# A change to a kernel

A Trainium2 kernel in raw Bass. Each change is traced through the code before it is run; then its result is given, and at the end why.

## The inputs

From the reference program:

~~~python
D_MODEL = 1024
BATCH = 1
SEQ = 256
DEPTH = 2
A_HEADS = 4
A_DK = 64
A_DV = 64
B_HEADS = 8
B_GROUPS = 2
B_HPG = B_HEADS // B_GROUPS
B_DH = 64
C_HEADS = 4
C_DH = 64
MIX_WIDTH = A_HEADS * A_DV + B_HEADS * B_DH + C_HEADS * C_DH
D_FF = 4 * D_MODEL
ROPE_THETA = 500000.0
ROT_DIM = B_DH // 4
EPS = 1e-6
NEG_BIG = -1e30
POS_BIG = 1e30
TINY = 1e-30
HGRN_CHUNK = 64
CMP_BLOCK = 32
CMP_STRIDE = 16
CMP_HIDDEN = 128
SEL_BLOCK = 64
SEL_TOPK = 16
WINDOW = 512
NSA_QBLOCK = 64
FOX_QBLOCK = 128
IN_SPLIT = (
    A_HEADS * A_DK, A_HEADS * A_DK, A_HEADS * A_DV, A_HEADS * A_DV,
    B_HEADS * B_DH,
    B_GROUPS * B_DH, B_GROUPS * B_DH,
    B_GROUPS * B_DH, B_GROUPS * B_DH,
    B_GROUPS * B_DH, B_GROUPS * B_DH,
    3 * B_HEADS,
    C_HEADS * C_DH, C_HEADS * C_DH, C_HEADS * C_DH, C_HEADS,
)
IN_WIDTH = sum(IN_SPLIT)
CTX_LEN = 256
GRID_W = 64
HALF = 0.5
D_FF_2 = 2816
N_ADA = 9
CONV_CH = 384
CONV_K = 31
N_HEADS = 8
Q_LORA = 384
KV_LORA = 256
QK_NOPE = 64
def setup_inputs(seed=0):
    out = dict(first_inputs(seed))
    for name, value in second_inputs(seed + 1).items():
        if name != "x":
            out[name + "_2"] = value
    return out
def setup_inputs(seed=0):
    import zlib
    import numpy as np
    out = dict(_drawn_inputs(seed))
    spreads = {}
    factors = {'norm1_g': 2.701,
     'hgrn_lb_logits': 4.128,
     'hgrn_onorm_g': 7.458,
     'nsa_qn_g': 8.0,
     'nsa_kn_g': 8.0,
     'nsa_cmp_pos': 8.0,
     'fox_qn_g': 8.0,
     'fox_kn_g': 8.0,
     'fox_fb': 54.104,
     'ctx_2': 8.0,
     'c_ctx_2': 3.484,
     'b_ada_2': 5.036,
     'g_ffn1_2': 8.0,
     'g_mix_2': 8.0,
     'b_dw_2': 63.257,
     'ln_g_conv_2': 64.0,
     'ln_b_conv_2': 64.0,
     'b_pw_conv_2': 50.68,
     'g_qnorm_2': 8.0,
     'w_uq_2': 4.855,
     'g_kvnorm_2': 8.0,
     'b_fourier_2': 57.067,
     'b_bgate_2': 41.358,
     'g_ffn2_2': 8.0,
     'g_final_2': 7.745}
    for name, (base, spread) in spreads.items():
        noise = np.random.default_rng([zlib.crc32(name.encode()), seed]).standard_normal(out[name].shape)
        drawn = base * np.exp(spread * noise) if base else spread * noise
        out[name] = jnp.asarray(drawn.astype(out[name].dtype))
    for name, factor in factors.items():
        out[name] = (out[name] * factor).astype(out[name].dtype)
    return out
~~~

## The kernel

This version passes the check below. Parts that the changes do not touch are left out, as marked.

~~~python
from contextlib import ExitStack
import itertools
import numpy as np
import concourse.bass as bass
from concourse import mybir
F32 = mybir.dt.float32
U32 = mybir.dt.uint32
F32R = mybir.dt.float32r
BF16 = mybir.dt.bfloat16
ALU = mybir.AluOpType
ACT = mybir.ActivationFunctionType
AX_X = mybir.AxisListType.X
P = 128
D = 1024
KT = D // P
T = 256
TT = T // P
DEPTH = 2
# ... lines 19 to 24 left out
N_CMP = 15
# ... lines 26 to 33 left out
CT = 3
QH = 8
# ... lines 36 to 45 left out
        self.chunk, self.group, self.n, self.tiles, self.cpg = chunk, group, n, tiles, len(tiles)
# ... lines 47 to 50 left out
        self.pattern, self.chunk, self.times, self.at = pattern, chunk, times, at
class Group:
    def __init__(self, m, at, i, per):
        self.m, self.at, self.i, self.per = m, at, i, per
class Unit:
    def __init__(self, kind, tt, h=0, g=0, j=0, first=False, last=False):
        self.kind, self.tt, self.h, self.g, self.j = kind, tt, h, g, j
        self.first, self.last = first, last
SLOTS = 4
SLOT_TILES = 8
# ... lines 61 to 72 left out
ADA_FROM = [0] + list(itertools.accumulate(ADA_QUADS))
# ... lines 74 to 113 left out
PLAN = stream_plan()
def period(chunks):
    return next(n for n in range(2, 2 * SLOTS + 1, 2) if n * chunks % SLOTS == 0)
def segments():
    out, seen, pos = [], {}, 0
    for lin in PLAN.values():
# ... lines 120 to 137 left out
    at, out = 0, {}
# ... lines 139 to 220 left out
        for name, (at, n) in at_of.items():
# ... lines 222 to 226 left out
def pack_params(a):
# ... lines 228 to 235 left out
    for l in range(DEPTH):
# ... lines 237 to 245 left out
        r = {"g1": chan(a["g_ffn1_2"][l]), "gm": chan(a["g_mix_2"][l]),
             "g2": chan(a["g_ffn2_2"][l]),
             "dw": a["w_dw_2"][l].T.reshape(CT, P, CONV_K).transpose(1, 0, 2),
# ... lines 249 to 255 left out
        for name, (at, n) in at_of.items():
# ... lines 257 to 270 left out
def pack_stream(a):
# ... lines 272 to 296 left out
    for l in range(DEPTH):
        w = a["w_in"][l]
        for lo, hi in ((256, 512), (0, 256), (1792, 1920), (2048, 2176), (1024, 1536), (2328, 2840),
                       (1536, 1792), (768, 1024)):
            halves(tiles(w[:, lo:hi]), 8)
        token_major = [tiles(np.concatenate([w[:, 2304:2328], w[:, 3096:3100]], 1))]
        token_major += [tiles(w[:, lo:hi]) for lo, hi in ((512, 768), (1920, 2048), (2176, 2304), (2840, 3096))]
# ... lines 304 to 325 left out
    for l in range(DEPTH):
# ... lines 327 to 333 left out
        uq = a["w_uq_2"][l].reshape(384, QH, QK)
        ukv = a["w_ukv_2"][l].reshape(256, QH, NOPE + 64)
        for r in range(ROPE_TILES):
            halves(tiles(uq[:, ROPES * r:ROPES * (r + 1), NOPE:].reshape(384, P)), 3)
        for h in range(0, QH, 2):
            halves(tiles(uq[:, h:h + 2, :NOPE].reshape(384, P)), 3)
        for h in range(0, QH, 2):
# ... lines 341 to 344 left out
        pw, four, om = (tiles(a[n][l]) for n in ("w_pw_conv_2", "w_fourier_2", "w_o_mla_2"))
        merging("mrg_conv", l, pw, gate[0:8])
        merging("mrg_four", l, four, gate[16:24])
# ... lines 348 to 353 left out
class Semaphores:
    def __init__(self, sem):
# ... lines 356 to 414 left out
        self.att_o = sem("att_o")
# ... lines 416 to 426 left out
        self.ln_out = sem("ln_out")
# ... lines 428 to 438 left out
        self.f_sb = sem("f_sb")
# ... lines 440 to 447 left out
        self.w_hi = sem("w_hi")
        self.w_lo = sem("w_lo")
        self.norm_value = sem("norm_value")
        self.norm_hi = sem("norm_hi")
        self.hid_lo = sem("hid_lo")
        self.split_normed = sem("split_normed")
        self.consts1 = sem("consts1")
# ... lines 455 to 460 stand in the diff
    with ExitStack() as stack:
        free = [-(-nc.sbuf_base // 32) * 32]
        def sb(name, shape, dt=F32):
            at = free[0]
            free[0] += -(-4 * int(np.prod(shape[1:])) // 32) * 32
            assert free[0] <= nc.sbuf_usable_end, name
            return nc.alloc_sbuf_tensor_at(name, shape, dt, offset=at)
        def sem(name):
            return stack.enter_context(nc.semaphore(name))
        ring_at = free[0]
        ring = [sb(f"ring{n}", [P, SLOT_TILES * P]) for n in range(SLOTS)]
        w_lo = [nc.alloc_sbuf_tensor_at(f"w_lo{n}", [P, SLOT_TILES * P], F32R, offset=ring_at + 4 * SLOT_TILES * P * n)
                for n in range(SLOTS)]
        w_hi = sb("w_hi", [P, SLOTS, SLOT_TILES * P], F32R)
# ... lines 475 to 479 left out
        work_at = free[0]
        work = sb("work", [P, 14336])
        up_hi = nc.alloc_sbuf_tensor_at("up_hi", [P, FF1, T], F32R, offset=hid_at)
        up_lo = nc.alloc_sbuf_tensor_at("up_lo", [P, FF1, T], F32R, offset=work_at + 4 * 4608)
        hid_hi = nc.alloc_sbuf_tensor_at("hid_hi", [P, FF2, 2 * T], F32R, offset=hid_at)
        hid_lo_a = nc.alloc_sbuf_tensor_at("hid_lo_a", [P, FF2 - 2, 2 * T], F32R, offset=work_at + 4 * 4096)
# ... lines 486 to 491 stand in the diff
        par0 = sb("par0", [P, PARAM_SETS[0][1]])
        par12 = sb("par12", [P, max(PARAM_SETS[1][1], PARAM_SETS[2][1])])
        mods = sb("mods", [P, DEPTH, 2 * 72])
        conds = sb("conds", [P, D])
        small = sb("small", [P, 404])
        sb("masks", [P, P])
        masks_at = free[0] - 4 * P
        mask_parts = nc.alloc_sbuf_tensor_at("mask_parts", [P, 2, P], BF16, offset=masks_at)
        ident_b, causal_b = mask_parts[:, 0, :], mask_parts[:, 1, :]
        sq = work[:, 4096:8192].rearrange("p (m t) -> p m t", t=2 * T)
        bank = [stack.enter_context(nc.psum_tensor(f"bank{b}", [P, 512], F32)) for b in range(8)]
# ... lines 503 to 516 left out
        limit = sum(x.n * x.cpg for x in PLAN.values()) if 2 in blocks else PLAN["ffn1", 0].chunk
# ... lines 518 to 530 left out
        HT = 2 * T
# ... lines 532 to 554 left out
        (mx, negmx, smu, rcp, lb, lb_t, lb_u, gate_b, lf, lx, ly, lz, qkg, hk, hv, kcn, kcb, krot, c_max, c_sum, c_rcp,
         eps_col, one_col) = carve(small, [4, 4, 4, 4, 4, 4, 4, 48, 8, 8, 8, 8, 10, 30, QH * N_CMP, 30, 30, 30, QH, QH,
                                           QH, 1, 1])
        gate = gate_b.rearrange("p (t c) -> p t c", t=TT)
        heads_n = QH * N_CMP
        own_b, c_sm, c_pt_b = carve(sm_b, [QH * DH, P, TT * P])
        own_v = own_b.rearrange("p (h d) -> p h d", h=QH)
# ... lines 562 to 567 left out
        cvo = hid[:, 18 * HT:21 * HT].rearrange("p (m t) -> p m t", t=HT)
        att = z[:, 0:4, :]
        four = z[:, 6:10, :]
# ... lines 571 to 573 left out
        cvq = f1_b[:, 0:CT * HT].rearrange("p (m t) -> p m t", t=HT)
# ... lines 575 to 579 left out
        cvp_b = v2_b[:, 0:CT * 2 * TP]
        cvp = cvp_b.rearrange("p (m s t) -> p m s t", m=CT, s=2)
        landed = [sem(f"landed{s}") for s in range(SLOTS)]
        used = [sem(f"used{s}") for s in range(SLOTS)]
        drained = [sem(f"drained{p}") for p in range(2)]
        s = Semaphores(sem)
        def turns(eng, lin, tail=0):
            per = period(lin.cpg)
# ... lines 588 to 590 left out
            if end - first // per < 2:
                for m in range(lin.n):
                    yield Group(m, m, 0, per)
                return
            for m in range(first):
                yield Group(m, m, 0, per)
            with eng.Fori(first // per, end) as i:
                for j in range(per):
                    yield Group(i * per + j, j, i, per)
            for m in range(end * per, lin.n):
                yield Group(m, m, 0, per)
        def turns_behind(eng, lin):
            per = period(lin.cpg)
            end = (lin.n - 2) // per
            looped = end - 1 >= 2
            for m in range(per if looped else lin.n):
                yield Group(m, m, 0, per), (Group(m - 1, m - 1, 0, per) if m else None)
            if looped:
                with eng.Fori(1, end) as i:
                    for j in range(per):
                        yield Group(i * per + j, j, i, per), Group(i * per + (j - 1), j - 1, i, per)
                for m in range(end * per, lin.n):
                    yield Group(m, m, 0, per), Group(m - 1, m - 1, 0, per)
            yield None, Group(lin.n - 1, lin.n - 1, 0, per)
        def slot_of(lin, g, c):
            return (lin.chunk + g.at * lin.cpg + c) % SLOTS
        def turn_of(lin, g, c):
            return (lin.chunk + g.at * lin.cpg + c) // SLOTS + g.i * (g.per * lin.cpg // SLOTS)
        def wait_weights(pe, lin, g, c):
            pe.wait_ge(landed[slot_of(lin, g, c)], (turn_of(lin, g, c) + 1) * 16)
        def split_number(lin, g, j):
            return lin.split0 + g.at * len(lin.split) + j + g.i * (g.per * len(lin.split))
        def split_high(act, lin, g, j):
            n_split = len(lin.split)
            at = Group(g.m, g.at + j // n_split, g.i, g.per)
            c = lin.split[j % n_split]
            slot = slot_of(lin, at, c)
            wait_weights(act, lin, at, c)
            w = lin.tiles[c] * P
            act.activation(w_hi[:, slot, 0:w], ring[slot][:, 0:w], ACT.Copy).then_inc(s.w_hi, 1)
        def wait_last(eng, lin):
            chunk = lin.chunk + (lin.n - 1) * lin.cpg + lin.own - 1
            eng.wait_ge(used[chunk % SLOTS], chunk // SLOTS + 1)
        def second_of(lin):
            if len(lin.split) > 1:
                return Group(0, 0, 0, period(lin.cpg)), lin.split[1]
            return Group(1, 1, 0, period(lin.cpg)), lin.split[0]
        def early_splits(split, eng, lin):
            for j in range(1, lin.early):
                split(eng, lin, Group(0, 0, 0, period(lin.cpg)), j)
        def split_low(eng, lin, g, j):
            n_split = len(lin.split)
            at = Group(g.m, g.at + j // n_split, g.i, g.per)
            c = lin.split[j % n_split]
            slot = slot_of(lin, at, c)
            number = split_number(lin, g, j)
            eng.wait_ge(s.w_hi, number + 1)
            w = lin.tiles[c] * P
            eng.tensor_tensor(w_lo[slot][:, 0:w], ring[slot][:, 0:w], w_hi[:, slot, 0:w].bitcast(F32),
                              ALU.subtract).then_inc(s.w_lo, 1)
        def first_split(split, eng, lin):
            split(eng, lin, Group(0, 0, 0, period(lin.cpg)), 0)
        def splits_ahead(split, eng, lin, g, following=None):
            for j in range(1, len(lin.split) + 1):
                split_ahead(split, eng, lin, g, j, following)
        def split_ahead(split, eng, lin, g, j, following=None):
# ... lines 657 to 665 left out
            elif following is not None and (at == 0 or at == 1 and not following.both_early and following.shift):
                split(eng, following, Group(0, 0, 0, period(following.cpg)), at)
        def wait_split(pe, lin, g, c):
            pe.wait_ge(s.w_lo, split_number(lin, g, lin.split.index(c)) + 1)
        def split_product(pe, lin, g, c, dst, wait_part, x_hi, x_lo, start=True, stop=True, order=None, by_row=False):
            wait_split(pe, lin, g, c)
            slot = slot_of(lin, g, c)
            order = order or range(lin.tiles[c])
            def low_pass(k):
                if g.at == 0:
                    wait_part(0, k)
                pe.matmul(dst, w_lo[slot][:, k * P:(k + 1) * P], x_hi(k), start=(start and k == order[0]), stop=False)
            def high_passes(k):
                high = w_hi[:, slot, k * P:(k + 1) * P]
                pe.matmul(dst, high, x_hi(k), start=False, stop=False)
                if g.at == 0:
                    wait_part(1, k)
                return pe.matmul(dst, high, x_lo(k), start=False, stop=(stop and k == order[-1]))
# ... lines 684 to 692 left out
            mm.then_inc(used[slot_of(lin, g, c)], 1)
# ... lines 694 to 697 left out
        def parity(lin, g):
            return (lin.group + g.at) % 2
        def wait_banks(pe, lin, g):
            before = (lin.group + g.at) // 2 + g.i * (g.per // 2)
            if not (isinstance(before, int) and before == 0):
                pe.wait_ge(drained[parity(lin, g)], before)
        def wait_products(eng, lin, g):
            c = lin.own - 1
            eng.wait_ge(used[slot_of(lin, g, c)], turn_of(lin, g, c) + 1)
# ... lines 707 to 736 left out
        def ada_pe(pe, l, t):
            for m in ada_started(l, t):
                h = [m < 4 * n for n in ADA_FROM[1:]].index(True)
                q, c = m // 4 - ADA_FROM[h], m % 4
                slot, turn = ada_chunk(m)
# ... lines 742 to 745 left out
                pe.wait_ge(landed[slot], (turn + 1) * 16)
# ... lines 747 to 754 left out
                mm.then_inc(used[slot], 1)
        def ada_act(act, l, t):
            for h in ada_done(l, t - 1):
                slot, turn = ada_chunk(4 * ADA_FROM[h + 1] - 1)
                act.wait_ge(used[slot], turn + 1)
# ... lines 760 to 762 left out
        def ada_dve(dve, l, t):
            for h in ada_done(l, t - 3):
# ... lines 765 to 768 left out
                for j in range(4):
                    src = ada_bank(h)[:, n * j:n * (j + 1)]
# ... lines 771 to 773 left out
        def row_dot(dve, lin, g, c, to):
            slot = slot_of(lin, g, c)
# ... lines 776 to 779 left out
            dve.scalar_tensor_tensor(out=ring[slot][:, :], in0=ring[slot][:, :], scalar=1.0, in1=crow[:, D:2 * D],
                                     op0=ALU.mult, op1=ALU.mult, accum_out=to[:, 1:2]).then_inc(used[slot], 1)
# ... lines 782 to 808 left out
        def norm_act(act, n, lin=None, before=None):
# ... lines 810 to 887 left out
        def unit_scores(pe, x):
# ... lines 889 to 898 left out
            for hh in range(2):
                rows = slice(hh * DH, hh * DH + DH)
                dst = half_scores(x, hh)[:, 0:x.keys]
# ... lines 902 to 906 left out
            for hh in range(2):
                dst = half_scores(x, hh)[:, 0:x.keys]
# ... lines 909 to 924 left out
        def unit_values(pe, x):
# ... lines 926 to 928 left out
            if x.first and x.o >= 1:
                pe.wait_ge(s.att_o, x.o)
# ... lines 931 to 954 left out
        def unit_max(dve, x):
# ... lines 956 to 958 left out
            if x.kind == "cmp":
                dst = c_sm[:, 0:heads_n].rearrange("p (h k) -> p h k", h=QH)
                pairs_of = c_sm[:, 0:heads_n].rearrange("p (m hh k) -> p m hh k", hh=2, k=N_CMP)
                for hh in range(2):
                    src = half_scores(x, hh)[:, 0:heads_n // 2].rearrange("p (m k) -> p m k", m=QH // 2)
# ... lines 964 to 969 left out
                dve.tensor_tensor(dst, dst, c_max.unsqueeze(2).broadcast_to([P, QH, N_CMP]),
                                  ALU.subtract).then_inc(s.att_m, 1)
# ... lines 972 to 1035 left out
        def unit_out(act, x):
# ... lines 1037 to 1040 left out
            act.activation(mixt[:, m, x.tt * P:(x.tt + 1) * P], bank[7][:, 0:P],
                           ACT.Copy).then_inc(s.att_o, 1)
        def attention_act(act, l, units):
            for n in range(len(units) + 2):
# ... lines 1045 to 1053 left out
                if n == len(units):
                    act.wait_ge(s.att_o, N_OUTS1 // DEPTH * (l + 1) - 2)
# ... lines 1056 to 1087 left out
        def hg_out_pe(pe, l):
            pe.wait_ge(s.hg_sc, (l + 1) * HG_STEPS)
            for kt in range(2):
                for hh in range(2):
                    rows, c0 = slice(hh * DH, hh * DH + DH), 128 + (2 * kt + hh) * DH
                    for tt in range(TT):
                        dst = bank[6][rows, kt * T + tt * P:kt * T + (tt + 1) * P]
# ... lines 1095 to 1127 left out
        def hg_grow_dve(dve, l, n):
# ... lines 1129 to 1147 left out
            else:
                dve.tensor_tensor(er, gr, mid, ALU.subtract).then_inc(s.hg_g, 1)
        def hg_decay_dve(dve, l, n):
# ... lines 1151 to 1153 left out
            if n == FAR:
                kl, ql = [t.rearrange("p (k h t) -> p k h t", k=2, h=2)[:, :, i, :] for t, i in ((kc, 0), (q8, 1))]
                eh = ee.rearrange("p (k h t) -> p k h t", k=2, h=2)
                dst = qk.rearrange("p (k h t) -> p k h t", k=2, h=2)
# ... lines 1158 to 1219 left out
        def mix_low(dve, l, part):
            rows = MIX_PARTS[part]
            dve.wait_ge(s.mix_hi, 3 * l + part + 1)
            dve.tensor_tensor(hn_lo[:, rows, 0:T], mixt[:, rows, :], hn_hi[:, rows, 0:T].bitcast(F32),
                              ALU.subtract).then_inc(s.mix_lo, 1)
        def input_product(pe, lin, g, c, dst, norm, w):
            def wait_part(part, k):
                if c == 0:
                    pe.wait_ge((s.norm_hi, s.split_normed)[part], KT * norm + k + 1)
            split_product(pe, lin, g, c, dst, wait_part, normed_hi(w), normed_lo(w))
        def first_pair(pe, lin, n, w):
            at = [(Group(0, 0, 0, period(lin.cpg)), 0), second_of(lin)]
            dst = [bank[2 * parity(lin, at[0][0])][:, 0:w]]
# ... lines 1233 to 1238 left out
            slot = [slot_of(lin, *at[c]) for c in range(2)]
            for c in range(2):
                pe.wait_ge(s.w_lo, lin.split0 + c + 1)
# ... lines 1242 to 1247 left out
            for c in range(2):
# ... lines 1249 to 1253 left out
                mm.then_inc(used[slot[c]], 1)
# ... lines 1255 to 1272 left out
        def compress_pe(pe, l, m, lin, g, c):
            which, part = divmod(m, 4)
            slot = slot_of(lin, g, c)
# ... lines 1276 to 1285 left out
            mm.then_inc(used[slot], 1)
# ... lines 1287 to 1290 left out
        def block1_pe(pe, l):
# ... lines 1292 to 1304 left out
            for m in range(lin.n):
# ... lines 1306 to 1316 left out
                mm.then_inc(used[slot_of(lin, g, 0)], 1)
# ... lines 1318 to 1382 left out
        def compress_row(act, l, which, lin, g, c):
            slot = slot_of(lin, g, c)
            act.wait_ge(used[slot], turn_of(lin, g, c) + 1)
            act.activation(cmp_row[:, which, :], bank[1 + 2 * which][:, 0:P], ACT.Copy).then_inc(s.cmp_row, 1)
        def block1_act(act, l):
# ... lines 1388 to 1439 left out
            src = bank[3][:, P:P + 2 * N_CMP].rearrange("p (g n) -> p g n", g=2)
# ... lines 1441 to 1459 left out
            act.wait_ge(s.att_o, N_OUTS1 // DEPTH * (l + 1))
# ... lines 1461 to 1491 left out
        def norm1_dve(dve, n, gain):
# ... lines 1493 to 1499 left out
            for k in range(KT):
                dve.wait_ge(s.norm_hi, KT * n + k + 1)
                dve.tensor_tensor(hn_lo[:, k, 0:T], sq[:, k, 0:T], hn_hi[:, k, 0:T].bitcast(F32),
                                  ALU.subtract).then_inc(s.split_normed, 1)
# ... lines 1504 to 1512 left out
        def add_to_residual(dve, lin, following, context=False, looped=True):
# ... lines 1514 to 1535 left out
        def bounds_dve(dve):
# ... lines 1537 to 1540 left out
            dve.tensor_tensor(lb[:, 2:4], b, lb_u[:, 0:2], ALU.subtract).then_inc(s.lb, 1)
# ... lines 1542 to 1566 left out
        def block1_dve(dve, l):
# ... lines 1568 to 1647 left out
            for g, prev in turns_behind(dve, lin):
                if g is not None:
                    splits_ahead(split_low, dve, lin, g, PLAN["down", l])
                if prev is not None:
# ... lines 1652 to 1655 left out
                    dve.tensor_tensor(up_lo[:, prev.m, :], tmp3[:, q, 0:T], up_hi[:, prev.m, :].bitcast(F32),
                                      ALU.subtract).then_inc(s.up_lo, 1)
# ... lines 1658 to 1667 left out
        def block1_pool(pool, l):
# ... lines 1669 to 1677 left out
            for w in range(2):
                wait_drained(pool, PLAN["in_t", l], 14 + w)
                for g in range(2):
                    rows = slice(g * DH, g * DH + DH)
                    for h in range(2):
                        src = proj[rows, 14 + w, 16 * h:16 * h + 16 * N_CMP].rearrange("p (n l) -> p l n", l=16)
# ... lines 1684 to 1688 left out
        def seqs(l):
            return 2 if l < DEPTH - 1 else 1
        def both(ap, w):
            return ap[:, 0:w].rearrange("p (s t) -> p s t", t=T)
        def units_block2(l):
            out = [Unit("lat", tt, h=h) for tt in range(TT) for h in range(QH)]
            if seqs(l) == 2:
                out += [Unit("ctx", TT + tt, h=2 * x) for tt in range(TT) for x in range(QH // 2)]
            u0 = N_UNITS1 + sum(len(units_block2(i)) for i in range(l))
            o0 = N_OUTS1 + sum(len(units_block2(i)) for i in range(l))
            v0 = N_VALUES1 + sum(len(units_block2(i)) for i in range(l))
            for n, x in enumerate(out):
                x.u, x.o, x.v = u0 + n, o0 + n, v0 + n
                x.heads = 1 if x.kind == "lat" else 2
                x.keys = 4 * P // x.heads
                x.key0 = 0 if x.kind == "lat" else T
            return out
# ... lines 1706 to 1718 left out
        def latent_values(pe, x):
            pe.wait_ge(s.att_c, x.u + 1)
            pe.wait_ge(s.att_o, x.o - 1 if x.heads == 1 else x.o)
            kt = 4 // x.heads
# ... lines 1723 to 1762 left out
        def latent_out(act, x):
            act.wait_ge(s.att_v, x.v + 1)
            rows = slice((x.h % 2) * DH, (x.h % 2) * DH + DH) if x.heads == 1 else slice(0, P)
            act.activation(att[rows, x.h // 2, x.tt * P:(x.tt + 1) * P], bank[7][rows, 0:P],
                           ACT.Copy).then_inc(s.att_o, 1)
# ... lines 1768 to 1808 left out
        def gated_add(dve, l, lin, which, w, following, w_next):
# ... lines 1810 to 1813 left out
            for g in turns(dve, lin, tail=2):
                if lin.cpg > lin.own:
# ... lines 1816 to 1862 left out
        def ffn_act(act, l, which):
# ... lines 1864 to 1869 left out
            for g, prev in turns_behind(act, lin):
                if g is not None:
                    split_ahead(split_high, act, lin, g, 1, out)
                if prev is not None:
                    q = parity(lin, prev)
                    act.wait_ge(used[slot_of(lin, prev, 0)], turn_of(lin, prev, 0) + 1)
                    act.activation(tmp2[:, q, 0:norm_width(n)], bank[2 * q][:, 0:norm_width(n)],
                                   ACT.Silu).then_inc(s.silu, 1)
                if g is not None:
                    split_ahead(split_high, act, lin, g, 2, out)
# ... lines 1880 to 1882 left out
            for g in turns(act, out, tail=2):
                splits_ahead(split_high, act, out, g, after_ffn(l, which))
# ... lines 1885 to 1888 left out
        def ffn_dve(dve, l, which):
# ... lines 1890 to 1894 left out
            for g, prev in turns_behind(dve, lin):
                if g is not None:
                    split_ahead(split_low, dve, lin, g, 1, out)
                if prev is not None:
# ... lines 1899 to 1904 left out
                    dve.tensor_copy(hid_hi[:, prev.m, 0:w], tmp3[:, q, 0:w])
                    dve.drain()
                    low = hid_low(prev.m) if isinstance(prev.m, int) else hid_lo_a[:, prev.m, :]
                    dve.tensor_tensor(low[:, 0:w], tmp3[:, q, 0:w], hid_hi[:, prev.m, 0:w].bitcast(F32),
                                      ALU.subtract).then_inc(s.hid_lo, 1)
                if g is not None:
                    split_ahead(split_low, dve, lin, g, 2, out)
                    if lin.cpg > lin.own:
# ... lines 1913 to 1918 left out
        def fourier_steps(l):
            first = [(1, c, tt, gp) for c in range(seqs(l)) for tt in range(TT) for gp in range(2)]
            steps = first + [(2, g, 0, 0) for g in range(G4)]
            u0 = sum(len(fourier_steps(i)) for i in range(l))
            return [(u0 + n,) + x for n, x in enumerate(steps)]
        def latent_means(pe, l):
            w = seqs(l) * T
# ... lines 1926 to 1932 left out
        def fourier_pe(pe, l):
            wait_all_drained(pe, PLAN["lat_in", l])
            for n, (u, stage, a, tt, gp) in enumerate(fourier_steps(l)):
# ... lines 1936 to 1938 left out
                if u >= 2:
                    pe.wait_ge(s.f_sb, u - 1)
# ... lines 1941 to 1945 left out
                else:
                    if a == 0:
                        pe.wait_ge(s.f_sb, u)
                    for c in range(seqs(l)):
# ... lines 1950 to 1955 left out
        def latent_rstd(act, l):
            w = seqs(l) * T
# ... lines 1958 to 1963 left out
        def fourier_act(act, l):
            for n, (u, stage, a, tt, gp) in enumerate(fourier_steps(l)):
# ... lines 1966 to 1969 left out
                if stage == 1:
                    act.activation(f1[:, a, tt, 2 * gp:2 * gp + 2, :], b[:, :].rearrange("p (g c) -> p g c", g=2),
                                   ACT.Copy).then_inc(s.f_sb, 1)
                else:
                    src = both(b, seqs(l) * T)
                    act.activation(both(four[:, a, :], seqs(l) * T)[:, :, 0:P + 1:P], src[:, :, 0:P + 1:P], ACT.Copy)
                    act.activation(sine_half(l, a), src[:, :, P + 1:T], ACT.Copy).then_inc(s.f_half, 1)
        def sine_half(l, a):
            return both(tmp2[:, a % 2, :], seqs(l) * T)[:, :, 0:P - 1]
        def fourier_dve(dve, l, a):
            u = fourier_steps(l)[-G4 + a][0]
            dve.wait_ge(s.f_half, G4 * l + a + 1)
            src = both(bank[4 + u % 2], seqs(l) * T)[:, :, 1:P]
            dst = both(four[:, a, :], seqs(l) * T)
# ... lines 1984 to 2002 stand in the diff
            name, _, tile0 = BRANCHES[b]
            w = seqs(l) * T
            lin = PLAN[name, l]
            bias = param(f"bbg@@{l}").rearrange("p (m c) -> p m c", c=1)
            splits_ahead(split_high, act, lin, g, after_branch(l, b))
            wait_products(act, lin, g)
            act.activation(tmp2[:, parity(lin, g), 0:w], bank[2 * parity(lin, g) + 1][:, 0:w], ACT.Sigmoid,
                           bias=bias[:, g.m + tile0, :]).then_inc(s.sig_g, 1)
        def branch_dve(dve, l, b, g):
            w = seqs(l) * T
            lin = PLAN[BRANCHES[b][0], l]
            q = parity(lin, g)
            if lin.cpg > lin.own:
# ... lines 2016 to 2021 stand in the diff
                bias = 0.0
            dst = mrg[:, g.m, 0:w] if b == 0 else tmp4[q][:, 0:w]
            one = dve.scalar_tensor_tensor(out=dst, in0=bank[2 * q][:, 0:w], scalar=bias, in1=tmp2[:, q, 0:w],
                                           op0=ALU.add, op1=ALU.mult)
            if b == 0:
                one.then_inc(drained[q], 1)
# ... lines 2028 to 2031 left out
            if b == 2:
# ... lines 2033 to 2035 left out
                dve.tensor_tensor(mrg_lo[:, g.m, 0:w], mrg[:, g.m, 0:w], mrg_hi[:, g.m, 0:w].bitcast(F32),
                                  ALU.subtract).then_inc(s.mrg_lo, 1)
        def between_units(branch, eng, l, n):
            if 0 <= n < 2 * KT:
                branch(eng, l, n // KT, Group(n % KT, n % KT, 0, period(2)))
        def key_pair(copy, eng, l, m, *how):
            lin = PLAN["uk", l]
            g = Group(m, m, 0, lin.n)
# ... lines 2044 to 2047 left out
        def block2_pe(pe, l):
# ... lines 2049 to 2053 left out
            w = seqs(l) * T
            gated_pair(pe, PLAN["conv_in", l], n + 1, w)
            lin = PLAN["lat_in", l]
            for m in range(lin.n):
                g, wg = Group(m, m, 0, lin.n), 2 * T if m < 3 else w
                wait_banks(pe, lin, g)
                input_product(pe, lin, g, 0, bank[2 * parity(lin, g)][:, 0:wg], n + 1, wg)
# ... lines 2061 to 2064 left out
            for m in range(lin.n):
                g = Group(m, m, 0, lin.n)
                wait_banks(pe, lin, g)
                wait_weights(pe, lin, g, 0)
                for k in range(3):
                    mm = pe.matmul(bank[2 * parity(lin, g)][:, 0:w], ring[slot_of(lin, g, 0)][:, k * P:(k + 1) * P],
                                   z[:, 3 + k, 0:w], start=(k == 0), stop=(k == 2))
                mm.then_inc(used[slot_of(lin, g, 0)], 1)
                if m in TURN_BEHIND:
                    u = TURN_BEHIND[m]
                    if u == 0:
                        pe.wait_ge(s.f_sb, fourier_steps(l)[-1][0] + 1)
# ... lines 2077 to 2080 left out
            for k in range(CT):
                mm = pe.matmul(bank[7][:, 0:w], const(2, "ones_ct"), cvo[:, k, 0:w], start=(k == 0), stop=(k == CT - 1))
            mm.then_inc(s.ln_ms, 1)
            lin = PLAN["uk", l]
            for m in range(lin.n):
                g = Group(m, m, 0, lin.n)
                wait_banks(pe, lin, g)
                wait_weights(pe, lin, g, 0)
                for k in range(2):
                    mm = pe.matmul(bank[2 * parity(lin, g)][:, :], ring[slot_of(lin, g, 0)][:, k * P:(k + 1) * P],
                                   z[:, k, :], start=(k == 0), stop=(k == 1))
                mm.then_inc(used[slot_of(lin, g, 0)], 1)
                if m == 1:
                    pe.wait_ge(s.ln_sq, l + 1)
                    for k in range(CT):
                        mm = pe.matmul(bank[7][:, 0:w], const(2, "ones_ct"), cvq[:, k, 0:w],
                                       start=(k == 0), stop=(k == CT - 1))
# ... lines 2098 to 2100 left out
            for g in turns(pe, lin):
                wait_weights(pe, lin, g, 0)
                for tt in range(4):
# ... lines 2104 to 2107 left out
                    for k in range(2):
                        mm = pe.matmul(bank[4 + tt][:, :], z[:, k, tt * P:(tt + 1) * P],
                                       ring[slot_of(lin, g, 0)][:, k * 4 * P:(k + 1) * 4 * P],
                                       start=(k == 0), stop=(k == 1))
                    if tt < 3:
                        mm.then_inc(s.uv_mm, 1)
                mm.then_inc(used[slot_of(lin, g, 0)], 1)
            wait_all_drained(pe, PLAN["uq", l])
            wait_all_drained(pe, PLAN["uk", l])
# ... lines 2117 to 2123 stand in the diff
                    latent_scores(pe, units[i + 1])
                if i == 1:
                    pe.wait_ge(s.v_done, 4 * (l + 1))
                if 1 <= i <= len(units):
# ... lines 2128 to 2134 stand in the diff
            for g in turns(pe, lin):
                wait_banks(pe, lin, g)
                split_product(pe, lin, g, 0, bank[2 * parity(lin, g)][:, 0:w],
                              lambda part, k: pe.wait_ge(s.mrg_lo, KT * l + k + 1),
                              lambda k: mrg_hi[:, k, 0:w], lambda k: mrg_lo[:, k, 0:w], by_row=True)
            ffn_pe(pe, l, 2)
        def block2_act(act, l):
            n = 2 * DEPTH + 3 * l
            w = seqs(l) * T
# ... lines 2144 to 2147 left out
            for g in turns(act, lin, tail=2):
                splits_ahead(split_high, act, lin, g, PLAN["lat_in", l])
# ... lines 2150 to 2153 left out
            for g in range(lin.n):
                g = Group(g, g, 0, period(1))
                splits_ahead(split_high, act, lin, g)
# ... lines 2157 to 2167 left out
            for m in range(lin.n):
                g = Group(m, m, 0, lin.n)
                b = bank[2 * parity(lin, g)]
                wait_products(act, lin, g)
                if m < ROPE_TILES:
                    last = act.activation(qrope[:, m, :], b[:, 0:T], ACT.Copy)
                    if seqs(l) == 2:
# ... lines 2175 to 2183 left out
            act.activation(k2[NOPE:QK, :, :], z[NOPE:QK, 2, :].unsqueeze(1).broadcast_to([ROPE, QH, HT]), ACT.Copy)
            act.wait_ge(s.ln_cen, l + 1)
            act.activation(cvq[:, :, 0:w], cvo[:, :, 0:w], ACT.Square).then_inc(s.ln_sq, 1)
# ... lines 2187 to 2193 left out
            for g in turns(act, lin):
                for tt in range(4):
                    if tt == 2:
                        act.preload_act_table(ACT.Silu)
                        act.wait_ge(s.ln_n, l + 1)
                        for k in range(CT):
                            last = act.activation(cvo[:, k, 0:w], cvo[:, k, 0:w], ACT.Silu,
                                                  bias=param(f"lnb@@{l}")[:, k:k + 1])
                        last.then_inc(s.ln_out, 1)
                    if tt < 3:
                        act.wait_ge(s.uv_mm, 3 * l + tt + 1)
# ... lines 2205 to 2212 stand in the diff
                between_units(branch_act, act, l, i)
                if 1 <= i <= len(units):
                    latent_copy(act, units[i - 1])
                if i >= 2:
                    latent_out(act, units[i - 2])
            act.preload_act_table(ACT.Sigmoid)
            for g in turns(act, PLAN["mrg_mla", l], tail=2):
                branch_act(act, l, 2, g)
            for g in turns(act, PLAN["mix_out", l], tail=2):
                splits_ahead(split_high, act, PLAN["mix_out", l], g, PLAN["ffn2", l])
            ffn_act(act, l, 2)
        def latent_normed(dve, l):
            w = seqs(l) * T
# ... lines 2226 to 2233 left out
        def block2_dve(dve, l):
            w = seqs(l) * T
# ... lines 2236 to 2239 left out
            for g in turns(dve, lin, tail=2):
                splits_ahead(split_low, dve, lin, g, PLAN["lat_in", l] if seqs(l) == 1 else None)
                wait_products(dve, lin, g)
                dve.wait_ge(s.cv_in, CT * l + g.m + 1)
                dve.tensor_tensor(cvp[:, g.m, 0:seqs(l), PAD:PAD + T], both(bank[2 * parity(lin, g)], w),
# ... lines 2245 to 2247 left out
            for k in range(CONV_K):
                for m in range(CT):
                    src = cvp[:, m, 0:seqs(l), k:k + T]
                    dst = both(cvo[:, m, :], w)
                    if k == 0:
                        last = dve.tensor_scalar(dst, src, taps[:, m, 0:1], param(f"bdw@@{l}")[:, m:m + 1],
                                                 ALU.mult, ALU.add)
                    else:
                        last = dve.scalar_tensor_tensor(out=dst, in0=src, scalar=taps[:, m, k:k + 1], in1=dst,
                                                        op0=ALU.mult, op1=ALU.add)
                if seqs(l) == 1 and k in LOW_AFTER_TAP:
                    m = LOW_AFTER_TAP[k]
                    split_low(dve, PLAN["lat_in", l], Group(m, m, 0, period(1)), 0)
# ... lines 2261 to 2286 left out
            for k in range(CT):
                last = dve.tensor_tensor(cvo[:, k, 0:w], cvo[:, k, 0:w], bank[7][:, 0:w], ALU.subtract)
# ... lines 2289 to 2292 left out
            for k in range(CT):
                last = dve.scalar_tensor_tensor(out=cvo[:, k, 0:w], in0=cvo[:, k, 0:w],
# ... lines 2295 to 2298 left out
            units = units_block2(l)
            first_split(split_low, dve, PLAN["mrg_conv", l])
# ... lines 2301 to 2319 left out
        def _(sp):
            sp.dma_start(res[:, 0:KT // 2, 0:T], x_cm[:, 0:KT // 2, :]).then_inc(s.x_in, 16)
            for seg in SEGMENTS:
# ... lines 2323 to 2325 left out
                per = period(n_pat)
                times = min(seg.times, (limit - seg.chunk) // n_pat)
                def load(k, at, i):
                    for c, w in enumerate(seg.pattern):
                        chunk = seg.chunk + at * n_pat + c
                        slot, turn = chunk % SLOTS, chunk // SLOTS + i * (per * n_pat // SLOTS)
                        if not (isinstance(turn, int) and turn == 0):
                            sp.wait_ge(used[slot], turn)
# ... lines 2334 to 2338 left out
                        sp.dma_start(ring[slot][:, 0:w * P], streams[w][number]).then_inc(landed[slot], 16)
# ... lines 2340 to 2410 left out
        def _(pool):
            pool.wait_ge(s.consts, 32)
            for l in range(DEPTH):
                block1_pool(pool, l)
            if 2 in blocks:
                for l in range(DEPTH):
                    pad_pool(pool, l)
                    if seqs(l) > 1:
# ... lines 2419 to 2424 stand in the diff
    from concourse import mybir as _mybir
    from concourse.bass_utils import run_bass_kernel_spmd as _run
    a = {name: _np.asarray(v) for name, v in inputs.items()}
    nc = _bacc.Bacc("TRN2", target_bir_lowering=False, num_devices=1)
    arrays = {}
    def given(name, v):
# ... lines 2431 to 2441 left out
~~~

## The check

Each version is built for the chip and then run in the instruction-level simulator with its race detector on. The run must end, and the outputs must be finite and agree with the reference within bounds. A version can fail by a data race, a semaphore race, a deadlock, NaN or inf, wrong values, a read of memory that it has not written, or a refusal by the build. The simulator fills memory that was never written with NaN and refuses most reads of bytes that still belong to an earlier tile.

## Change 1, to the kernel above

~~~diff
--- before.py
+++ after.py
@@ -455,6 +455,9 @@
         self.mix_hi = sem("mix_hi")
         self.mix_lo = sem("mix_lo")
         self.mrg_lo = sem("mrg_lo")
+        self.branch_w = sem("branch_w")
+        self.source_hi = sem("source_hi")
+        self.source_lo = sem("source_lo")
         self.up_v = sem("up_v")
         self.up_lo = sem("up_lo")
 def kernel_program(nc, streams, consts, params, x_cm, ctx_cm, out_cm, blocks=(1, 2)):
@@ -486,6 +489,7 @@
         hid_lo_b = nc.alloc_sbuf_tensor_at("hid_lo_b", [P, 2, 2 * T], F32R, offset=work_at + 4 * 2048)
         mrg_hi = nc.alloc_sbuf_tensor_at("mrg_hi", [P, KT, 2 * T], F32R, offset=hid_at + 4 * 10 * 2 * T)
         mrg_lo = nc.alloc_sbuf_tensor_at("mrg_lo", [P, KT, 2 * T], F32R, offset=work_at + 4 * 4096)
+        means_r = nc.alloc_sbuf_tensor_at("means_r", [P, 2, 2 * T], F32R, offset=work_at + 4 * 3072)
         con0 = sb("con0", [P, CONST_SETS[0][1]])
         con12 = sb("con12", [P, max(CONST_SETS[1][1], CONST_SETS[2][1] + 2 * D)])
         crow = con12[:, CONST_SETS[2][1]:CONST_SETS[2][1] + 2 * D]
@@ -1984,19 +1988,95 @@
             dve.tensor_tensor(dst[:, :, 1:P], src, sine_half(l, a), ALU.add)
             dve.tensor_tensor(dst[:, :, T - 1:P:-1], src, sine_half(l, a), ALU.subtract).then_inc(s.f_sb, 1)
         BRANCHES = (("mrg_conv", 3, 0), ("mrg_four", 4, 16), ("mrg_mla", 4, 8))
+        SOURCE_AT = (0, 3, 7)
+        def source_hi(b, k):
+            if b == 0:
+                return means_r[:, k, :] if k < 2 else hid_hi[:, 21, :]
+            if b == 1:
+                return hid_hi[:, (4, 5, 18, 19)[k], :]
+            return hid_hi[:, 6 + k, :]
+        def source_lo(b, k):
+            return hid_hi[:, (18, 6, 0)[b] + k, :]
+        def source_rows(l, b):
+            return 11 * l + SOURCE_AT[b]
         def branch_pe(pe, l, b, g):
             name, kt, _ = BRANCHES[b]
             w = seqs(l) * T
             lin = PLAN[name, l]
+            wait_banks(pe, lin, g)
+            input_product(pe, lin, g, 1, bank[2 * parity(lin, g) + 1][:, 0:w], 2 * DEPTH + 3 * l + 1, w)
+            slot, dst = slot_of(lin, g, 0), bank[2 * parity(lin, g)][:, 0:w]
+            pe.wait_ge(s.branch_w, g.m + (KT * (3 * l + b) + 1))
+            for k in range(kt):
+                if g.at == 0:
+                    pe.wait_ge(s.source_hi, source_rows(l, b) + k + 1)
+                pe.matmul(dst, w_lo[slot][:, k * P:(k + 1) * P], source_hi(b, k)[:, 0:w], start=(k == 0), stop=False)
+            for k in range(kt):
+                high = w_hi[:, slot, k * P:(k + 1) * P]
+                pe.matmul(dst, high, source_hi(b, k)[:, 0:w], start=False, stop=False)
+                if g.at == 0:
+                    pe.wait_ge(s.source_lo, source_rows(l, b) + k + 1)
+                mm = pe.matmul(dst, high, source_lo(b, k)[:, 0:w], start=False, stop=(k == kt - 1))
+            mm.then_inc(used[slot], 1)
+        def branch_weights(pool, l, b, m):
+            lin = PLAN[BRANCHES[b][0], l]
+            g, w = Group(m, m, 0, period(lin.cpg)), BRANCHES[b][1] * P
+            slot = slot_of(lin, g, 0)
+            wait_weights(pool, lin, g, 0)
+            pool.tensor_copy(w_hi[:, slot, 0:w], ring[slot][:, 0:w])
+            pool.drain()
+            pool.tensor_tensor(w_lo[slot][:, 0:w], ring[slot][:, 0:w], w_hi[:, slot, 0:w].bitcast(F32),
+                               ALU.subtract).then_inc(s.branch_w, 1)
+        def source_high(pool, b, k, lo, hi):
             src = (cvo, four, att)[b]
-            wait_banks(pe, lin, g)
-            for k in range(kt):
-                if k == 0:
-                    wait_weights(pe, lin, g, 0)
-                mm = pe.matmul(bank[2 * parity(lin, g)][:, 0:w], ring[slot_of(lin, g, 0)][:, k * P:(k + 1) * P],
-                               src[:, k, 0:w], start=(k == 0), stop=(k == kt - 1))
-            mm.then_inc(used[slot_of(lin, g, 0)], 1)
-            input_product(pe, lin, g, 1, bank[2 * parity(lin, g) + 1][:, 0:w], 2 * DEPTH + 3 * l + 1, w)
+            return pool.tensor_copy(source_hi(b, k)[:, lo:hi], src[:, k, lo:hi])
+        def source_low(pool, b, k, lo, hi):
+            src = (cvo, four, att)[b]
+            return pool.tensor_tensor(source_lo(b, k)[:, lo:hi], src[:, k, lo:hi],
+                                      source_hi(b, k)[:, lo:hi].bitcast(F32), ALU.subtract)
+        def source_split(pool, b, ks, w):
+            for k in ks:
+                source_high(pool, b, k, 0, w).then_inc(s.source_hi, 1)
+            pool.drain()
+            for k in ks:
+                source_low(pool, b, k, 0, w).then_inc(s.source_lo, 1)
+        def wait_branch(pool, l, b):
+            lin = PLAN[BRANCHES[b][0], l]
+            g = Group(KT - 1, KT - 1, 0, period(lin.cpg))
+            pool.wait_ge(used[slot_of(lin, g, 0)], turn_of(lin, g, 0) + 1)
+        def branches_pool(pool, l):
+            w = seqs(l) * T
+            units = units_block2(l)
+            branch_weights(pool, l, 0, 0)
+            pool.wait_ge(s.ln_out, l + 1)
+            source_split(pool, 0, range(CT), w)
+            branch_weights(pool, l, 0, 1)
+            pool.wait_ge(s.f_sb, fourier_steps(l)[-1][0] + 1)
+            source_split(pool, 1, (0, 1), w)
+            for m in range(2, KT):
+                branch_weights(pool, l, 0, m)
+            branch_weights(pool, l, 1, 0)
+            wait_branch(pool, l, 0)
+            source_split(pool, 1, (2, 3), w)
+            for m in range(1, KT):
+                branch_weights(pool, l, 1, m)
+            branch_weights(pool, l, 2, 0)
+            wait_branch(pool, l, 1)
+            if seqs(l) == 2:
+                pool.wait_ge(s.att_o, units[2 * QH - 1].o + 1)
+                for k in range(4):
+                    source_high(pool, 2, k, 0, T)
+                pool.drain()
+                for k in range(4):
+                    source_low(pool, 2, k, 0, T)
+            for k in range(4):
+                last = units[2 * QH + 4 + k] if seqs(l) == 2 else units[QH + 2 * k + 1]
+                pool.wait_ge(s.att_o, last.o + 1)
+                source_high(pool, 2, k, w - T, w).then_inc(s.source_hi, 1)
+                pool.drain()
+                source_low(pool, 2, k, w - T, w).then_inc(s.source_lo, 1)
+            for m in range(1, KT):
+                branch_weights(pool, l, 2, m)
         def after_branch(l, b):
             return PLAN[BRANCHES[b + 1][0] if b < 2 else "mix_out", l]
         def branch_act(act, l, b, g):
@@ -2016,6 +2096,7 @@
                 row_dot(dve, lin, g, 2, row_of(BRANCHES[b][0], l, g.m))
             splits_ahead(split_low, dve, lin, g, after_branch(l, b))
             dve.wait_ge(s.sig_g, g.m + (KT * (3 * l + b) + 1))
+            dve.wait_ge(used[slot_of(lin, g, 0)], turn_of(lin, g, 0) + 1)
             if b < 2:
                 bias = param((f"bpw@@{l}", f"bfour@@{l}")[b]).rearrange("p (m c) -> p m c", c=1)[:, g.m, :]
             else:
@@ -2117,7 +2198,6 @@
             pe.wait_ge(s.v_done, 4 * l + 2)
             units = units_block2(l)
             latent_scores(pe, units[0])
-            pe.wait_ge(s.ln_out, l + 1)
             for i in range(len(units) + 2):
                 between_units(branch_pe, pe, l, i)
                 if i + 1 < len(units):
@@ -2128,7 +2208,6 @@
                     latent_turn(pe, units[i - 1])
                 if i >= 2:
                     latent_values(pe, units[i - 2])
-            pe.wait_ge(s.att_o, units[-1].o + 1)
             for g in turns(pe, PLAN["mrg_mla", l]):
                 branch_pe(pe, l, 2, g)
             lin = PLAN["mix_out", l]
@@ -2205,8 +2284,9 @@
                     else:
                         wait_products(act, lin, g)
                     act.activation(v2[:, tt, :], bank[4 + tt][:, :], ACT.Copy).then_inc(s.v_done, 1)
+                    if tt == 0:
+                        first_split(split_high, act, PLAN["mrg_conv", l])
             units = units_block2(l)
-            first_split(split_high, act, PLAN["mrg_conv", l])
             for i in range(len(units) + 2):
                 if i < len(units):
                     latent_exp(act, units[i])
@@ -2419,6 +2499,7 @@
                         pool.wait_ge(s.w_lo, PLAN["lat_in", l].split0)
                         for g in turns(pool, PLAN["lat_in", l]):
                             split_low(pool, PLAN["lat_in", l], g, 0)
+                    branches_pool(pool, l)
 def kernel(**inputs):
     import numpy as _np
     import concourse.bacc as _bacc
~~~

### Trace

Step 1. The diff, in order.
- Semaphores `branch_w`, `source_hi`, `source_lo` are added.
- `means_r` [P,2,512] F32R is laid over work words 3072..4095.
- New helpers `source_hi`, `source_lo`, `source_rows`. `branch_pe` does the gate product (c=1) first, then a three-pass product for c=0.
- Pool helpers split c=0 weights into `w_hi`/`w_lo` and the sources into `means_r` and hid rows.
- `branch_dve` gains a wait on `used` of c=0.
- `block2_pe` loses its waits on `ln_out` and on `att_o`.
- ACT's `first_split` of `mrg_conv` moves into the `uv` loop, after tt=0.
- Pool calls `branches_pool` per layer.

Step 2. Space and names. `means_r` aliases `work`, so nothing is allocated. It ends at word 4096, where `mrg_lo` and `hid_lo_a` begin, and starts where `hid_lo_b` (2048+1024) ends. What else `work` holds at 3072..4095 is left out. Three semaphores join a list with some 100 source lines; the limit is below the 256 on the core, of which some are reserved. `hid_hi` row 21 is the last of 22 rows.

Step 3. Weight split of c=0, first trip. Pool waits `landed[slot]`, copies ring to `w_hi[:, slot, 0:384]`, drains, then subtracts in place into `w_lo[slot]` and raises `branch_w`. Could the old `w_hi[slot]` still be read by PE? SP loads a slot only after `sp.wait_ge(used[slot], turn)`, and `used` is raised by the product's last matmul, so `landed` implies the old reader is done. The same chain covers a DVE row chunk in between. Can SP overwrite the ring under Pool? PE raises `used` only after `branch_w`, and Pool raised that last. Closed in both directions.

Step 4. Count of `branch_w`. PE waits `g.m + KT*(3l+b) + 1`. Pool issues m=0..7 for b=0, 1, 2: the sequence 0 | 1 | 2..7, then 0 | 1..7, then 0 | 1..7, which is 24 per layer. l=0 b=1 m=0 waits 9, the ninth increment. l=1 b=2 m=7 waits 48, the last. Exact.

Step 5. Source counts. `source_split` raises 3 for b=0, 2+2 for b=1, and b=2 raises 4 in its k loop: 11 per layer. `SOURCE_AT` is 0, 3, 7 and `11*l` is the base. The first b=2 pass over columns 0:T raises nothing, but the later increment of each semaphore follows a `pool.drain()`. PE checks at `g.at == 0`; inside a Fori that repeats a constant wait already met. Fine.

Step 6. Are the split operands intact? For b=0, `source_lo(0,k)` is row 18+k, and `cvo` is `hid[:, 18*HT:21*HT]`: the same bytes. The subtraction reads `cvo` and `source_hi` elementwise and writes in place, after all highs and a drain. High rows are `means_r` 0, 1 and row 21, so no low overwrites a high. For b=1, highs are rows 4, 5, 18, 19 and lows 6..9. Rows 18, 19 hold conv's lows, and the (2,3) part runs after `wait_branch(pool, l, 0)`, which waits PE's conv group 7, c=0: the last reader in the new order. For b=2, highs 6..9 and lows 0..3 come after `wait_branch(pool, l, 1)`. `mrg_hi` is rows 10..17, disjoint.

Step 7. Readiness of the sources. `ln_out` is raised after ACT's last Silu over `cvo`, so the removed PE wait is covered by `source_hi`/`source_lo`. `four`: Pool waits `f_sb` at the last step plus one; the DVE increment there follows ACT's part through `f_half`. Attention: l=0 has 16 lat units and 8 ctx units. Unit 15 closes columns 0:T. Unit 20+k is tt=3, x=k, which closes row k columns T:2T. With one sequence, unit 8+2k+1 is tt=1, h=2k+1, which completes row k. The removed PE wait on the last `att_o` is replaced.

Step 8. Is anything live in hid rows 0..9 when Pool writes? The carve of `hid` is left out. Rows 4..7 are written early, after `ln_out` and all of `f_sb`, when f1 and `cvq` have been consumed. With two sequences, rows 0..3 are written 0:T after the lat units and T:2T only as ctx row k ends; with one, row k is written only after unit 8+2k+1. No printed line puts a live reader there, so no fault is shown; the placement stays the main uncertainty.

Step 9. PE order reversal. ACT's `wait_products` waits c = own-1 = 1, the gate, which now finishes first. ACT reads bank 2q+1 while PE may write bank 2q: different banks. DVE reads bank 2q; would `sig_g` suffice? No longer, and the added `dve.wait_ge(used[slot_of(lin, g, 0)], turn_of(lin, g, 0) + 1)` supplies it. `wait_banks` precedes both products, and b=0 drains after DVE's read. Call sites of `wait_last` on a branch, if any, are left out.

Step 10. Accumulation. The first low matmul has `start=(k == 0)`, the rest False, stop at the last high-by-low. The gate's start flag acts on bank 2q+1 only. Stationary and moving operands are F32R throughout, each written through an F32R output.

Step 11. Deadlock over Pool. Pool's first wait is conv chunk 0 landed, then `ln_out`. PE asks for `branch_w` only from the unit loop on, after `uv`. ACT reaches `ln_out` at tt=2 without Pool. `f_sb` is complete before units, since PE itself waits it at `u == 0`. With two chunks per group, four's chunk 0 is relative chunk 16, needing `used` of 12, conv group 6. With three it is 24, needing 20, the row dot of group 6; DVE gets there. Four's group 7 runs at PE iteration 15, within 18 iterations (26 for l=0). Attention on PE does not wait for Pool's b=2 work. No cycle.

Step 12. The moved `first_split`. It waits `mrg_conv` chunk C+1. C-1 is `uv`, so C+1 needs `used` of C-3, a `uk` chunk finished before `uv_mm` is raised. It does not need `uv` itself. The `w_hi` numbering keeps its order: lat_in, then mrg_conv.

Step 13. Legality. All Pool operands lie in SBUF; source, high and low share partitions 0..127, so each Q7 core reads only what it wrote. The Trainium skill's GPSIMD page warns of stale reads across cores for consecutive Pool instructions; that case does not arise, and a drain stands between as well. Pool already wrote F32R by `split_low(pool, ...)`.

Step 14. Weighing. Counts, slots, bank waits and order all close on printed lines. The riskiest new access is the in-place reuse of rows 18, 19 for four's highs, closed by `wait_branch(pool, l, 0)`; next is DVE's read of bank 2q, closed by its new `used` wait. The residual risk is a hidden tenant of `means_r` or rows 0..9, which could be a data race or a refused read. The forecast is a pass.

Verdict before the run: it passes the check (chance of passing: 75 in 100).

### Result

The version passed the check. It also gave the right result on a Trainium2 chip.

## Why change 1 passed

A near version read memory that it had not written, or went out of bounds:

~~~text
RuntimeError: Attempt to read data for sbuf tensor ring3_52 (id: 9) accessed memory that's potentially conflicting with
  - w_lo3_56 (line 475, 
~~~

From that version to this one:

~~~diff
--- before.py
+++ after.py
@@ -2501,5 +2501,4 @@
                             split_low(pool, PLAN["lat_in", l], g, 0)
                     branches_pool(pool, l)
-                    branches_pool(pool, l)
 def kernel(**inputs):
     import numpy as _np
~~~

Each branch chunk may be split only once, because the split destroys its input. `branch_weights` reads `ring[slot]`, then its `tensor_tensor` writes `w_lo[slot]` over the same bytes. What keeps this right is one pass per chunk. `wait_weights(pool, lin, g, 0)` holds Pool until the DMA for that turn has landed. SP refills the slot only after `sp.wait_ge(used[slot], turn)`, and PE raises `used` after waiting `branch_w`. The single `branches_pool(pool, l)` call gives 24 `branch_w` increments and 11 per source semaphore per layer, as PE's waits count them.

The near version calls it twice. All of the second call's waits name counts already reached, so they hold nothing back. Its `tensor_copy` then reads `ring[slot]` in a slot that may hold a `w_lo` residue. The message says exactly this: a read of `ring3` met bytes that belong to `w_lo3`. The reader is likely the repeated `pool.tensor_copy(w_hi[:, slot, 0:w], ring[slot][:, 0:w])`; the message names neither the instruction nor the layer. The deciding rule, that such bytes may not be read, comes from the checker and the message; the in-place overlay comes from the code.

The trace in hindsight. The forecast was right. Step 3 decided it, through the chain `landed`, `branch_w`, `used`; step 4 fixed the count that a repeated call would break, 24 per layer with 9 and 48 as samples. Steps 2 and 8 rested on left-out lines: the tenants of work words 3072..4095 and of hid rows 0..9. The pass, with the right result on the chip, settles those doubts for this version. Step 9 left the call sites of `wait_last` open, and the pass shows no harm there. The trace did not single out the in-place overwrite of `ring` by `w_lo` as the reason why a chunk must be split once.

To carry over. When a kernel moves the split of streamed weights to another engine and the low part overlays the source slot, check that each chunk is split exactly once between its landing and its release, and that the increments per layer equal the counts the consumer waits for.
